# PE idle matmuls and a ScalarE share of the gain multiply in the first-half input stage; new token split, in-place gain and output stores in the final FFN tail

A Trainium2 kernel in Tile, reviewed for correctness before it was run.

## The reference

~~~python
import jax, jax.numpy as jnp
from jax import lax
import numpy as np
D_MODEL = 1024
BATCH = 1
SEQ = 1024
DEPTH = 2
DEC_BATCH = 8
DEC_SEQ = 4
PAST_LEN = 8192
PAGE_SIZE = 128
RET_HEADS = 4
RET_QK_DIM = D_MODEL // RET_HEADS
RET_V_DIM = 2 * RET_QK_DIM
RET_QK_W = RET_HEADS * RET_QK_DIM
RET_V_W = RET_HEADS * RET_V_DIM
RET_CHUNK = 128
RET_ROPE_THETA = 10000.0
SWA_HEAD_DIM = 64
SWA_Q_HEADS = D_MODEL // SWA_HEAD_DIM
SWA_KV_HEADS = 4
SWA_GROUP = SWA_Q_HEADS // SWA_KV_HEADS
WINDOW = 128
SWA_BLOCK = WINDOW
ROPE_THETA = 500000.0
ROT_DIM = SWA_HEAD_DIM // 4
D_FF = 4 * D_MODEL
EPS = 1e-6
NEG = -1e30
kernel_name = "yoco_retention_swa_sink_decoder_step"
def rms_norm(x, g):
    xf = x.astype(jnp.float32)
    y = xf * lax.rsqrt(jnp.mean(xf * xf, axis=-1, keepdims=True) + EPS)
    return y.astype(x.dtype) * g.astype(x.dtype)
def rope(x, pos, inv_freq):
    half = inv_freq.shape[0]
    rot = 2 * half
    ang = pos[:, None] * inv_freq[None, :]
    cos = jnp.cos(ang)[None, :, None, :].astype(x.dtype)
    sin = jnp.sin(ang)[None, :, None, :].astype(x.dtype)
    x1 = x[..., :half]
    x2 = x[..., half:rot]
    return jnp.concatenate([x1 * cos - x2 * sin, x2 * cos + x1 * sin, x[..., rot:]], axis=-1)
def ret_inv_freq():
    return 1.0 / (RET_ROPE_THETA ** jnp.linspace(0.0, 1.0, RET_QK_DIM // 2, dtype=jnp.float32))
def partial_inv_freq():
    half = ROT_DIM // 2
    return ROPE_THETA ** (-jnp.arange(half, dtype=jnp.float32) / half)
def retention_chunkwise(q, k, v, state0, chunk):
    B, T, H, dk = q.shape
    n = T // chunk
    log_g = jnp.log1p(-jnp.exp2(-5.0 - jnp.arange(H, dtype=jnp.float32)))
    idx = jnp.arange(chunk, dtype=jnp.float32)
    rel = idx[:, None] - idx[None, :]
    intra = jnp.where(rel[None] >= 0, jnp.exp(log_g[:, None, None] * jnp.maximum(rel, 0.0)[None]), 0.0)
    q_decay = jnp.exp(log_g[:, None] * (idx[None, :] + 1.0))
    k_decay = jnp.exp(log_g[:, None] * (chunk - 1.0 - idx[None, :]))
    chunk_decay = jnp.exp(log_g * chunk)[None, :, None, None]
    def to_chunks(a):
        return jnp.moveaxis(a.reshape(B, n, chunk, H, a.shape[-1]), 1, 0)
    def step(S, qkv):
        qc, kc, vc = qkv
        sc = jnp.einsum('bihd,bjhd->bhij', qc, kc) * intra[None]
        o = jnp.einsum('bhij,bjhe->bihe', sc, vc)
        o = o + jnp.einsum('bihd,hi,bhde->bihe', qc, q_decay, S)
        S = chunk_decay * S + jnp.einsum('bjhd,hj,bjhe->bhde', kc, k_decay, vc)
        return S, o
    S, o = lax.scan(step, state0, (to_chunks(q), to_chunks(k), to_chunks(v)))
    o = jnp.moveaxis(o, 0, 1).reshape(B, T, H, v.shape[-1])
    return o, S
def retention_layer(h, pos, state0, g_pre, w_in, w_out, g_post):
    B, T, _ = h.shape
    x = rms_norm(h, g_pre)
    proj = x @ w_in
    q = proj[..., :RET_QK_W].reshape(B, T, RET_HEADS, RET_QK_DIM)
    k = proj[..., RET_QK_W:2 * RET_QK_W].reshape(B, T, RET_HEADS, RET_QK_DIM)
    v = proj[..., 2 * RET_QK_W:2 * RET_QK_W + RET_V_W].reshape(B, T, RET_HEADS, RET_V_DIM)
    gate = proj[..., 2 * RET_QK_W + RET_V_W:]
    inv = ret_inv_freq()
    q = rope(q, pos, inv)
    k = rope(k, pos, inv) * (RET_QK_DIM ** -0.5)
    chunk = RET_CHUNK if T % RET_CHUNK == 0 else T
    o, S = retention_chunkwise(q.astype(jnp.float32), k.astype(jnp.float32),
                               v.astype(jnp.float32), state0.astype(jnp.float32), chunk)
    o = o * lax.rsqrt(jnp.mean(o * o, axis=-1, keepdims=True) + EPS)
    o = o.astype(h.dtype).reshape(B, T, RET_V_W) * jax.nn.silu(gate)
    return h + rms_norm(o @ w_out, g_post), S
def shared_kv(h, pos, g_kv, w_kv):
    B, T, _ = h.shape
    kv = (rms_norm(h, g_kv) @ w_kv).reshape(B, T, 2, SWA_KV_HEADS, SWA_HEAD_DIM)
    k = rope(kv[:, :, 0], pos, partial_inv_freq())
    return k, kv[:, :, 1]
def sink_attention(q, k, v, qpos, kpos, sinks):
    s = jnp.einsum('bnqkgd,bnskd->bnkgqs', q, k).astype(jnp.float32) * (SWA_HEAD_DIM ** -0.5)
    rel = qpos[:, :, None] - kpos[:, None, :]
    ok = (rel >= 0) & (rel < WINDOW) & (kpos[:, None, :] >= 0)
    s = jnp.where(ok[None, :, None, None], s, NEG)
    sk = sinks.astype(jnp.float32).reshape(SWA_KV_HEADS, SWA_GROUP)[None, None, :, :, None, None]
    sk = jnp.broadcast_to(sk, s.shape[:-1] + (1,))
    p = jax.nn.softmax(jnp.concatenate([s, sk], axis=-1), axis=-1)[..., :-1]
    return jnp.einsum('bnkgqs,bnskd->bnqkgd', p.astype(v.dtype), v)
def attend_prompt(q, k, v, sinks):
    B, T, H, hd = q.shape
    n = T // SWA_BLOCK
    qb = q.reshape(B, n, SWA_BLOCK, SWA_KV_HEADS, SWA_GROUP, hd)
    def band(a):
        ab = a.reshape(B, n, SWA_BLOCK, SWA_KV_HEADS, hd)
        prev = jnp.concatenate([jnp.zeros_like(ab[:, :1]), ab[:, :-1]], axis=1)
        return jnp.concatenate([prev, ab], axis=2)
    qpos = jnp.arange(T, dtype=jnp.int32).reshape(n, SWA_BLOCK)
    kpos = (jnp.arange(n, dtype=jnp.int32)[:, None] - 1) * SWA_BLOCK + jnp.arange(2 * SWA_BLOCK, dtype=jnp.int32)[None]
    o = sink_attention(qb, band(k), band(v), qpos, kpos, sinks)
    return o.reshape(B, T, H * hd)
def attend_sample(q, k_all, v_all, sinks, q_start):
    B, T, H, hd = q.shape
    S = k_all.shape[1]
    qpos = (q_start + jnp.arange(T, dtype=jnp.int32))[None]
    kpos = (q_start - (S - T) + jnp.arange(S, dtype=jnp.int32))[None]
    o = sink_attention(q.reshape(B, 1, T, SWA_KV_HEADS, SWA_GROUP, hd), k_all[:, None], v_all[:, None],
                       qpos, kpos, sinks)
    return o.reshape(B, T, H * hd)
def swa_layer(h, pos, attend, g_pre, w_q, w_o, g_post):
    B, T, _ = h.shape
    q = (rms_norm(h, g_pre) @ w_q).reshape(B, T, SWA_Q_HEADS, SWA_HEAD_DIM)
    q = rope(q, pos, partial_inv_freq())
    o = attend(q)
    return h + rms_norm(o @ w_o, g_post)
def ffn(h, g_pre, w1, w2, g_post):
    u = jax.nn.relu(rms_norm(h, g_pre) @ w1)
    return h + rms_norm((u * u) @ w2, g_post)
def setup_inputs(seed: int = 0) -> dict:
    key = jax.random.key(seed)
    ks = jax.random.split(key, 24)
    n_a = DEPTH // 2
    n_b = DEPTH - n_a
    w_cache = min(WINDOW, PAST_LEN)
    def nrm(k, shape, scale):
        return jax.random.normal(k, shape, jnp.float32) * scale
    def gain(k, shape):
        return 1.0 + 0.05 * jax.random.normal(k, shape, jnp.float32)
    w_in_width = 2 * RET_QK_W + 2 * RET_V_W
    kv_shape = (DEC_BATCH, w_cache, SWA_KV_HEADS, SWA_HEAD_DIM)
    return {
        "x_prompt": nrm(ks[0], (BATCH, SEQ, D_MODEL), 1.0),
        "x_sample": nrm(ks[1], (DEC_BATCH, DEC_SEQ, D_MODEL), 1.0),
        "state_ret": nrm(ks[2], (n_a, DEC_BATCH, RET_HEADS, RET_QK_DIM, RET_V_DIM), 0.5),
        "cache_k_win": nrm(ks[3], kv_shape, 1.0),
        "cache_v_win": nrm(ks[4], kv_shape, 1.0),
        "ret_norm_pre": gain(ks[5], (n_a, D_MODEL)),
        "ret_w_in": nrm(ks[6], (n_a, D_MODEL, w_in_width), D_MODEL ** -0.5),
        "ret_w_out": nrm(ks[7], (n_a, RET_V_W, D_MODEL), RET_V_W ** -0.5),
        "ret_norm_post": gain(ks[8], (n_a, D_MODEL)),
        "kv_norm": gain(ks[9], (D_MODEL,)),
        "w_kv": nrm(ks[10], (D_MODEL, 2 * SWA_KV_HEADS * SWA_HEAD_DIM), D_MODEL ** -0.5),
        "swa_norm_pre": gain(ks[11], (n_b, D_MODEL)),
        "swa_w_q": nrm(ks[12], (n_b, D_MODEL, SWA_Q_HEADS * SWA_HEAD_DIM), D_MODEL ** -0.5),
        "swa_sinks": nrm(ks[13], (n_b, SWA_Q_HEADS), 1.0),
        "swa_w_o": nrm(ks[14], (n_b, SWA_Q_HEADS * SWA_HEAD_DIM, D_MODEL), (SWA_Q_HEADS * SWA_HEAD_DIM) ** -0.5),
        "swa_norm_post": gain(ks[15], (n_b, D_MODEL)),
        "ffn_norm_pre": gain(ks[16], (DEPTH, D_MODEL)),
        "ffn_w1": nrm(ks[17], (DEPTH, D_MODEL, D_FF), D_MODEL ** -0.5),
        "ffn_w2": nrm(ks[18], (DEPTH, D_FF, D_MODEL), D_FF ** -0.5),
        "ffn_norm_post": gain(ks[19], (DEPTH, D_MODEL)),
    }
def reference(x_prompt, x_sample, state_ret, cache_k_win, cache_v_win,
              ret_norm_pre, ret_w_in, ret_w_out, ret_norm_post,
              kv_norm, w_kv,
              swa_norm_pre, swa_w_q, swa_sinks, swa_w_o, swa_norm_post,
              ffn_norm_pre, ffn_w1, ffn_w2, ffn_norm_post):
    n_a = DEPTH // 2
    def trunk(h, pos, ret_state0, make_attend):
        ret_states = []
        k = v = None
        attend = None
        for l in range(DEPTH):
            if l < n_a:
                h, S = retention_layer(h, pos, ret_state0[l], ret_norm_pre[l], ret_w_in[l],
                                       ret_w_out[l], ret_norm_post[l])
                ret_states.append(S)
            else:
                if l == n_a:
                    k, v = shared_kv(h, pos, kv_norm, w_kv)
                    attend = make_attend(k, v)
                b = l - n_a
                h = swa_layer(h, pos, functools_partial(attend, swa_sinks[b]), swa_norm_pre[b],
                              swa_w_q[b], swa_w_o[b], swa_norm_post[b])
            h = ffn(h, ffn_norm_pre[l], ffn_w1[l], ffn_w2[l], ffn_norm_post[l])
        return h, jnp.stack(ret_states), k, v
    def functools_partial(attend, sinks):
        return lambda q: attend(q, sinks)
    B_p, T_p, _ = x_prompt.shape
    pos_p = jnp.arange(T_p, dtype=jnp.float32)
    zero_state = jnp.zeros((n_a, B_p, RET_HEADS, RET_QK_DIM, RET_V_DIM), jnp.float32)
    y_prompt, state_ret_p, k_p, v_p = trunk(
        x_prompt, pos_p, zero_state,
        lambda k, v: (lambda q, sinks: attend_prompt(q, k, v, sinks)))
    w_p = min(WINDOW, T_p)
    k_win_p = k_p[:, T_p - w_p:]
    v_win_p = v_p[:, T_p - w_p:]
    B_s, T_s, _ = x_sample.shape
    pos_s = PAST_LEN + jnp.arange(T_s, dtype=jnp.float32)
    w_s = cache_k_win.shape[1]
    kv_all = {}
    def make_attend_sample(k, v):
        kv_all['k'] = jnp.concatenate([cache_k_win.astype(k.dtype), k], axis=1)
        kv_all['v'] = jnp.concatenate([cache_v_win.astype(v.dtype), v], axis=1)
        return lambda q, sinks: attend_sample(q, kv_all['k'], kv_all['v'], sinks, PAST_LEN)
    y_sample, state_ret_s, _, _ = trunk(x_sample, pos_s, state_ret, make_attend_sample)
    k_win_s = kv_all['k'][:, T_s:T_s + w_s]
    v_win_s = kv_all['v'][:, T_s:T_s + w_s]
    return (y_prompt, y_sample, state_ret_p, state_ret_s, k_win_p, v_win_p, k_win_s, v_win_s)
_drawn_inputs = setup_inputs
def setup_inputs(seed=0):
    import zlib
    import numpy as np
    out = dict(_drawn_inputs(seed))
    spreads = {}
    factors = {'swa_sinks': 5.181}
    for name, (base, spread) in spreads.items():
        noise = np.random.default_rng([zlib.crc32(name.encode()), seed]).standard_normal(out[name].shape)
        drawn = base * np.exp(spread * noise) if base else spread * noise
        out[name] = __import__('jax').numpy.asarray(drawn.astype(out[name].dtype))
    for name, factor in factors.items():
        out[name] = (out[name] * factor).astype(out[name].dtype)
    return out
~~~

## The kernel before

This version passed the check below.

Parts that the change does not touch are left out, as marked.

~~~python
from contextlib import ExitStack
import numpy as np
import concourse.bass as bass
import concourse.tile as tile
from concourse import mybir
from concourse._compat import with_exitstack
F32 = mybir.dt.float32
F32R = mybir.dt.float32r
I32 = mybir.dt.int32
U32 = mybir.dt.uint32
AF = mybir.ActivationFunctionType
ALU = mybir.AluOpType
PSUM = bass.MemoryType.PSUM
DRAM = bass.MemoryType.DRAM
P = 128
D = 1024
KT = D // P
SEQ = 1024
DB, DS = 8, 4
NS = DB * DS
PAST = 8192
RH, RK, RV = 4, 256, 512
HD, QH, KVH = 64, 16, 4
WIN = 128
DFF = 4096
EPS = 1e-6
NEG = -1e30
HC = 512
CH = 256
TT = [HC, HC + NS]
TM = HC + NS
PIECES = [[(0, 512)], [(0, 272), (272, 272)]]
RANGES = [[(0, 256), (256, 512)], [(0, 272), (272, 544)]]
FB = 512
NFB = DFF // FB
def _const_tables():
    f = np.float32
    pos = np.concatenate([np.arange(SEQ, dtype=f),
                          np.tile(f(PAST) + np.arange(DS, dtype=f), DB)])
# ... lines 40 to 77 left out
    trig = np.zeros((P, 2, 9, half), f)
    for i, tab in enumerate((pc, ps)):
        full = np.zeros((half, 9 * P), f)
        full[:, :pos.size] = tab
# ... lines 82 to 103 left out
def body(ctx, tc,
# ... lines 105 to 109 left out
         c_mcur, c_mt, c_amask, c_esel,
         y_prompt, y_sample, state_ret_p, state_ret_s, k_win_p, v_win_p, k_win_s, v_win_s):
    nc = tc.nc
    V, S, G, T = nc.vector, nc.scalar, nc.gpsimd, nc.tensor
# ... lines 114 to 116 left out
    cp = ctx.enter_context(tc.tile_pool(name="cp", bufs=1))
    wp = ctx.enter_context(tc.tile_pool(name="wp", bufs=1))
    xp = ctx.enter_context(tc.tile_pool(name="xp", bufs=1))
    yp = ctx.enter_context(tc.tile_pool(name="yp", bufs=1))
    npool = ctx.enter_context(tc.tile_pool(name="npool", bufs=1))
    banks = [ExitStack(), None]
    ctx.callback(lambda: banks[0].close())
    def bank_pool(name):
        banks[0].close()
        banks[1] = banks[0].enter_context(tc.tile_pool(name=name, bufs=1, space=PSUM))
    bank_pool("pp")
    dp = ctx.enter_context(tc.tile_pool(name="dp", bufs=1, space=DRAM))
    def mmps():
        return banks[1].tile([P, 512], F32, tag="mm", bufs=4, name="mm")
    def auxps():
        return banks[1].tile([P, 512], F32, tag="aux", bufs=4, name="aux")
    def x4(dt=F32R):
        return xp.tile([P, 4, TM], dt, tag="x4", bufs=13, name="x4")
    def yt(w=TM, dt=F32):
        return yp.tile([P, w], dt, tag="y", bufs=16, name="y")
    def nt(w=272, dt=F32):
        return npool.tile([P, w], dt, tag="n", bufs=11, name="n")
    WB = 3
    RATES = {'vg': (1.445, 1.54), 'core': (1.95, 3.135), 'cl': 6.936, 'x': 1.76, 'n1': 3.38, 'rp': 1.549, 'f0': 0.9, 's7': 1.25, 'nf0': 3.7, 'nf1': 2.9, 'at0': 2.6, 'wo0': 2.6, 'lt0': 2.6, 'at1': 3.8, 'smp': 3.8, 'wo1': 3.8, 'lt1': 3.8, 'fo': 0.9, 'warm': 8, 'w0': 5}
# ... lines 141 to 153 left out
    def tick(n=1.0):
        if pace[2]:
            return
        if sides:
            rate = sides[0][1]
            pace[1] += n * (pace[0] if rate is None else RATES[rate])
        while pace[1] >= 1.0:
            pace[1] -= 1.0
            advance()
    def drain():
        while sides:
            advance()
    def run(gen):
        for _ in gen:
            pass
    epsc = cp.tile([P, 1], F32, name="epsc")
    V.memset(epsc, EPS)
    warm = cp.tile([P, 1], F32, name="warm")
    S.activation(out=warm, in_=epsc, func=AF.Abs_reciprocal_sqrt)
    zero = nt(256)
    V.memset(zero, 0.0)
    wps = auxps()
    for _ in range(RATES["warm"]):
        T.matmul(wps[:, :256], lhsT=zero[:, :P], rhs=zero, start=True, stop=True)
    csm = cp.tile([P, c_small.shape[1]], F32, name="csm")
    nc.scalar.dma_start(out=csm, in_=c_small)
    ident = csm[:, 0:P]
    o_ = P
    kdec = csm[:, o_ + 1:o_ + 9]
    kdec_s = csm[:, o_ + 9:o_ + 13]
    bm = csm[:, o_ + 13:o_ + 21]
    onesd = cp.tile([P, P], F32R, name="onesd")
    gall = cp.tile([P, 72], F32, name="gall")
    gsrcs = [ret_norm_pre[0], ret_norm_post[0], kv_norm, swa_norm_pre[0], swa_norm_post[0], ffn_norm_pre[0],
             ffn_norm_pre[1], ffn_norm_post[0], ffn_norm_post[1]]
    g_first = cp.tile([P, KT], F32, name="g_first")
    cp.tile([P, 8], F32, name="even")
    def gains(i0, i1, eng):
        grow = nt(P)[:8 * (i1 - i0)]
        for i in range(i0, i1):
            eng.dma_start(out=grow[8 * (i - i0):8 * (i - i0) + 8], in_=gsrcs[i].rearrange("(k p) -> k p", p=P))
        yield
        gps = auxps()
        d = slice(8 * i0, 8 * i1)
        n = 8 * (i1 - i0)
        T.transpose(gps[:, :n], grow, ident[:n, :n])
        V.tensor_scalar(out=gall[:, d], in0=gps[:, :n], scalar1=-0.5, scalar2=None, op0=ALU.mult)
        if i0 == 0:
            V.tensor_copy(out=gall[:, 16:32], in_=gps[:, 16:32])
            S.copy(out=onesd, in_=csm[:, o_:o_ + 1].to_broadcast([P, P]))
        yield
    g_rpre, g_rpost, g_kv, g_spre, g_spost, g_f0, g_f1, g_fp0, g_fp1 = (gall[:, 8 * i:8 * i + 8] for i in range(9))
    hD = [dp.tile([P, KT, TT[i]], F32, name=f"hD{i}", tag=f"hD{i}") for i in range(2)]
    uD = [dp.tile([P, DFF // P, TT[i]], F32, name=f"uD{i}", tag=f"uD{i}") for i in range(2)]
    sA = [dp.tile([P, 2, RV], F32, name=f"sA{h}", tag=f"sA{h}") for h in range(RH)]
    def rsqrt(src, y, t, m, eps, scale):
        V.tensor_scalar(out=m, in0=src, scalar1=scale, scalar2=eps, op0=ALU.mult, op1=ALU.add)
        V.tensor_scalar(out=t.bitcast(I32), in0=m.bitcast(I32), scalar1=1, scalar2=None,
                        op0=ALU.logical_shift_right)
# ... lines 213 to 219 left out
    def norm_r(get, w):
        acc = nt()[:, :w]
        S.activation(out=acc, in_=get(0), func=AF.Square)
        for k in range(1, KT):
            sq = nt()[:, :w]
            S.activation(out=sq, in_=get(k), func=AF.Square)
            V.tensor_tensor(out=acc, in0=acc, in1=sq, op=ALU.add)
            if k == 4:
                yield
        hi, lo = nt(dt=F32R)[:, :w], nt(dt=F32R)[:, :w]
        S.copy(out=hi, in_=acc)
        V.tensor_tensor(out=lo, in0=acc, in1=f32(hi), op=ALU.subtract)
        yield
        st = auxps()[:, :w]
        T.matmul(st, lhsT=onesd, rhs=hi, start=True, stop=False)
        T.matmul(st, lhsT=onesd, rhs=lo, start=False, stop=True)
        y0, t = nt()[:, :w], nt()[:, :w]
        S.activation(out=y0, in_=st, func=AF.Abs_reciprocal_sqrt, bias=epsc)
        V.tensor_tensor(out=t, in0=y0, in1=y0, op=ALU.mult)
        V.scalar_tensor_tensor(out=t, in0=st, scalar=EPS, in1=t, op0=ALU.add, op1=ALU.mult)
        V.scalar_tensor_tensor(out=t, in0=t, scalar=3.0, in1=y0, op0=ALU.subtract, op1=ALU.mult)
        return t
    class Parts(list):
        def __init__(self, hi=None, lo=None):
            if hi:
# ... lines 245 to 250 left out
    class Quarters:
        def __init__(self, half, xs):
            s = self.s = RANGES[half][0][1]
            (h0, h1), (l0, l1) = xs.hi, xs.lo
            self.f = {}
            for n, h, l, o in (("A11", h0, l0, 0), ("A12", h1, l1, 0), ("A21", h0, l0, s), ("A22", h1, l1, s)):
                self.f[n] = (h[:, :, o:o + s], l[:, :, o:o + s])
        def build(self):
# ... lines 259 to 269 left out
            def minus(r, q, b):
                bh, bl = f[b]
                V.scalar_tensor_tensor(out=r, in0=q, scalar=-1.0, in1=f32(bh), op0=ALU.mult, op1=ALU.subtract)
                V.tensor_tensor(out=r, in0=r, in1=f32(bl), op=ALU.subtract)
            def cut(n, r):
                h, l = f[n]
                S.copy(out=h, in_=r)
# ... lines 277 to 294 left out
    class Seven:
# ... lines 296 to 300 left out
        def prep(self):
            raw, f = self.raw, self.f
            b11, b21, b12, b22 = raw[:, 0, 0:4], raw[:, 0, 4:8], raw[:, 1, 0:4], raw[:, 1, 4:8]
            def pair():
                return [wp.tile([P, 1024], F32R, tag=g, bufs=WB, name=g).rearrange("p (k c) -> p k c", k=8)
# ... lines 306 to 344 left out
    def seven(xq, wq, after):
        s = xq.s
        pool = banks[1]
        p1 = pool.tile([P, 512], F32, tag="p1", name="p1")[:, :s]
        px = pool.tile([P, 2, 512], F32, tag="px", name="px")[:, :, :s]
        py = pool.tile([P, 3, 512], F32, tag="py", name="py")[:, :, :s]
        p4 = pool.tile([P, 512], F32, tag="p4", name="p4")[:, :s]
# ... lines 352 to 356 left out
        def prod(ps, a, b):
            A, B = xq.rows(a), wq.rows(b)
# ... lines 359 to 378 left out
    def range_tile(w):
        return x4(F32).rearrange("p a b -> p (a b)")[:, :KT * w].rearrange("p (k c) -> p k c", k=KT)
    def norms(half, y=None, post=None, spill=True, keep=False, xs=None, pre=None):
        for c0, c1 in RANGES[half]:
            w = c1 - c0
            h = range_tile(w)
            G.dma_start(out=h, in_=hD[half][:, :, c0:c1])
            if y is not None:
# ... lines 387 to 394 left out
                if spill:
                    G.dma_start(out=hD[half][:, :, c0:c1], in_=h)
            if xs is not None:
                rb = yield from norm_r(lambda k: h[:, k], w)
                yield
                for k in range(KT):
                    tmp = nt()[:, :w]
                    V.scalar_tensor_tensor(out=tmp, in0=h[:, k], scalar=-0.5 if pre is None else pre[:, k:k + 1],
                                           in1=rb, op0=ALU.mult, op1=ALU.mult)
                    S.copy(out=xs[k][0][:, c0:c1], in_=tmp)
                    V.tensor_tensor(out=xs[k][1][:, c0:c1], in0=tmp, in1=f32(xs[k][0][:, c0:c1]), op=ALU.subtract)
                    if k % 4 == 3:
                        yield
    def load_w(src, kt, cols, by_k=False, gain=None, own=False):
        nk, w = (kt // 2, cols) if by_k else (kt, cols // 2)
        out = []
        for i in range(2):
            raw = wp.tile([P, 1024], F32, tag="wraw", bufs=2, name="wraw")
            rv = raw.rearrange("p (k c) -> p k c", c=w)
            part = src[i * nk * P:(i + 1) * nk * P] if by_k else src[:, i * w:(i + 1) * w]
            nc.sync.dma_start(out=rv, in_=part.rearrange("(k p) c -> p k c", p=P))
            if own:
                both = x4().rearrange("p a b -> p (a b)")
                hi, lo = both[:, :1024], both[:, 1024:2048]
            else:
                hi = wp.tile([P, 1024], F32R, tag="whi", bufs=WB, name="whi")
                lo = wp.tile([P, 1024], F32R, tag="wlo", bufs=WB, name="wlo")
# ... lines 422 to 426 left out
            else:
                for k in range(nk):
                    gk = gain[:, i * nk + k:i * nk + k + 1] if by_k else gain[:, k:k + 1]
                    S.activation(out=hv[:, k], in_=rv[:, k], func=AF.Copy, scale=gk)
                    V.scalar_tensor_tensor(out=lv[:, k], in0=rv[:, k], scalar=gk, in1=f32(hv[:, k]),
                                           op0=ALU.mult, op1=ALU.subtract)
# ... lines 433 to 442 left out
    def proj_fm(wb, m, xs, pcs):
        ps = [mmps() for _ in pcs]
        n = len(xs)
        for k in range(n):
            for i, (a, b) in enumerate(passes(wb(k, m), xs[k])):
                for p_, (o, w) in zip(ps, pcs):
                    T.matmul(p_[:, :w], lhsT=a, rhs=b[:, o:o + w],
                             start=(k == 0 and i == 0), stop=(k == n - 1 and i == 2))
            if k % 2:
                tick(2 * sum(w for _, w in pcs) / 4096)
        return [(p_[:, :w], o, w) for p_, (o, w) in zip(ps, pcs)]
    def acc_out(y, m, first, res):
        for ps, o, w in res:
# ... lines 456 to 459 left out
    def x_load(half, c, xt=None):
# ... lines 461 to 463 left out
        if c < 4:
            src = x_prompt[0, half * HC + c * P:half * HC + (c + 1) * P]
        else:
            src = x_sample.rearrange("b t d -> (b t) d")
        nc.sync.dma_start(out=xv, in_=src.rearrange("t (a f) -> t a f", a=2))
        return xt, xv, n
    def x_transpose(xv, q, n):
        ps = auxps()
        for k in range(4):
            T.transpose(ps[:, k * P:k * P + n], xv[:, q, k * P:(k + 1) * P], ident[:n, :n])
        return ps.rearrange("p (k t) -> p k t", k=4)[:, :, :n]
    def x_first(xs, rp):
        loads = [x_load(0, c) for c in range(2)]
        for c in range(4):
            if c == 2:
                loads += [x_load(0, c) for c in range(2, 4)]
            xt, xv, _ = loads[c]
            xn = xt[:, 2:4, :512]
            ss, y0, t = (npool.tile([P, 4], F32, tag=f"sm{i}", bufs=2, name="sm")[:, :1] for i in range(3))
            S.activation(out=xn, in_=xv, func=AF.Square, accum_out=ss)
            V.tensor_scalar(out=ss, in0=ss, scalar1=1.0 / D, scalar2=EPS, op0=ALU.mult, op1=ALU.add)
            S.activation(out=y0, in_=ss, func=AF.Abs_reciprocal_sqrt)
            V.tensor_tensor(out=t, in0=y0, in1=y0, op=ALU.mult)
            V.tensor_tensor(out=t, in0=ss, in1=t, op=ALU.mult)
            V.scalar_tensor_tensor(out=t, in0=t, scalar=3.0, in1=y0, op0=ALU.subtract, op1=ALU.mult)
            V.tensor_scalar(out=xn, in0=xv, scalar1=t, scalar2=-0.5, op0=ALU.mult, op1=ALU.mult)
            yield loads
            for q in range(2):
                pv = x_transpose(xn, q, P)
                d = slice(c * P, (c + 1) * P)
                tmp = rp.tile([P, 512], F32, tag="ob", bufs=3, name="xg").rearrange("p (k t) -> p k t", k=4)
                V.tensor_tensor(out=tmp, in0=pv, in1=g_first[:, 4 * q:4 * q + 4].unsqueeze(2).to_broadcast([P, 4, P]),
                                op=ALU.mult)
                S.copy(out=xs[q][0][:, :, d], in_=tmp)
                V.tensor_tensor(out=xs[q][1][:, :, d], in0=tmp, in1=f32(xs[q][0][:, :, d]), op=ALU.subtract)
            yield
    def x_store(half, loads=None):
        own = None if loads else [x4(F32) for _ in range(2)]
        for c in range(4 + half):
            xt, xv, n = loads[c] if loads else x_load(half, c, own[c % 2])
            for q in range(2):
                pv = x_transpose(xv, q, n)
                st = xt[:, 2 + q, :512].rearrange("p (k t) -> p k t", k=4)[:, :, :n]
                (S.copy if q else V.tensor_copy)(out=st, in_=pv)
                G.dma_start(out=hD[half][:, 4 * q:4 * q + 4, c * P:c * P + n], in_=st)
            yield
    def group_sum(out, ps, n, pool, tag, bufs):
        for i in range(1, n):
            t = pool.tile([NS, 512], F32, tag=tag, bufs=bufs, name="gsum")
            S.copy(out=t, in_=ps[i * NS:(i + 1) * NS])
            V.tensor_tensor(out=out, in0=ps[:NS] if i == 1 else out, in1=t, op=ALU.add)
    def sample_cols(xs, pool):
        t = pool.tile([P, KT, 2 * NS], F32R, tag="xsm", name="xsm")
        for k in range(KT):
            for i in range(2):
                (S.copy if i else V.tensor_copy)(out=t[:, k, i * NS:(i + 1) * NS], in_=f32(xs[k][i][:, HC:TM]))
        return t
    class Ret:
        def __init__(self, half, xs, rp):
# ... lines 523 to 525 left out
            self.cosT = rp.tile([P, TM], F32, tag="cosT", name="cosT")
            self.sinT = rp.tile([P, TM], F32, tag="sinT", name="sinT")
            nc.scalar.dma_start(out=self.cosT[:, :t_], in_=c_rcos[:, half * HC:half * HC + t_])
            nc.scalar.dma_start(out=self.sinT[:, :t_], in_=c_rsin[:, half * HC:half * HC + t_])
            self.y = None
            self.xsm = sample_cols(xs, rp) if half else None
        def qk_w(self, h, which):
            return load_w(ret_w_in[0][:, which * D + h * RK:which * D + (h + 1) * RK], KT, RK)
        def qk(self, h, pcs=None, first=None):
# ... lines 535 to 537 left out
            for which in range(2):
# ... lines 539 to 543 left out
                q0, q1 = yt(), yt()
                for (a, o, w), (b, _, _) in zip(r0, r1):
                    for s0 in range(0, w, 272):
                        s1 = min(w, s0 + 272)
                        c_, s_ = cosT[:, o + s0:o + s1], sinT[:, o + s0:o + s1]
                        d = slice(o + s0, o + s1)
                        aa, bb = a[:, s0:s1], b[:, s0:s1]
                        n = s1 - s0
                        t1, t2 = nt()[:, :n], nt()[:, :n]
                        V.tensor_tensor(out=t1, in0=aa, in1=c_, op=ALU.mult)
                        V.tensor_tensor(out=t2, in0=bb, in1=s_, op=ALU.mult)
                        V.tensor_tensor(out=q0[:, d], in0=t1, in1=t2, op=ALU.subtract)
                        t1, t2 = nt()[:, :n], nt()[:, :n]
                        V.tensor_tensor(out=t1, in0=bb, in1=c_, op=ALU.mult)
                        V.tensor_tensor(out=t2, in0=aa, in1=s_, op=ALU.mult)
                        V.tensor_tensor(out=q1[:, d], in0=t1, in1=t2, op=ALU.add)
                res.append((q0, q1))
            return res
        def v(self, h):
            half, xs, rp = self.half, self.xs, self.rp
            c0 = 2 * D + h * RV
            ps = [mmps() for _ in range(4)] + ([auxps()] if half else [])
            for hf in range(2):
                wb = load_w(ret_w_in[0][hf * 512:(hf + 1) * 512, c0:c0 + RV], 4, RV, by_k=True)
                for kk in range(4):
                    k = 4 * hf + kk
                    for c in range(len(ps)):
                        if c < 4:
                            prods = passes(tuple(x[:, c * P:(c + 1) * P] for x in xs[k]), wb(kk))
                        else:
                            prods = [(self.xsm[:, k], b) for b in wb(kk)]
                        for i, (a, b) in enumerate(prods):
                            T.matmul(ps[c][:a.shape[1]], lhsT=a, rhs=b, start=(k == 0 and i == 0),
                                     stop=(k == KT - 1 and i == len(prods) - 1))
                    tick(0.5)
            vs = []
            vl = x4()
            for c in range(len(ps)):
# ... lines 582 to 587 left out
                v = rp.tile([NS, RV], F32, tag="ob", bufs=3, name="v4")
                vst = rp.tile([P, RV], F32R, tag="vst", name="vst")
# ... lines 590 to 596 left out
        def g(self, h):
            c0 = 2 * D + RH * RV + h * RV
            sg = x4(F32)
            for j in range(2):
# ... lines 601 to 605 left out
        def gate_out(self, o_list, chunks, sg, og):
            rp = self.rp
            ss = npool.tile([P, 8], F32, tag="oss", bufs=2, name="oss")
            rows = P if chunks[0] < 4 else NS
            n = len(chunks)
            for i, ps in enumerate(o_list):
                junk = rp.tile([P, RV], F32, tag="ob", bufs=3, name="junk")
                S.activation(out=junk[:rows], in_=ps[:rows], func=AF.Square, accum_out=ss[:rows, i:i + 1])
            rs = [npool.tile([P, 8], F32, tag=f"rs{i}", bufs=2, name="rs")[:rows, :n] for i in range(3)]
            r = rsqrt(ss[:rows, :n], rs[0], rs[1], rs[2], EPS, 1.0 / RV)
            obs = []
            for i, (ps, c) in enumerate(zip(o_list, chunks)):
                ob = rp.tile([P, RV], F32, tag="ob", bufs=3, name="ob")
# ... lines 619 to 626 left out
                pr = rp.tile([P, RV], F32, tag="ob", bufs=3, name="pr").rearrange("p (m t) -> p m t", m=4)
# ... lines 628 to 631 left out
        def core(self, h, qk, vs, sg, og):
# ... lines 633 to 635 left out
            dt = rp.tile([P, 3 * P], F32, tag="dt", name="dt")
            G.dma_start(out=dt, in_=c_dtab[:, h * 3 * P:(h + 1) * 3 * P])
            qdec = rp.tile([P, CH], F32, tag="qdec", name="qdec")
            G.dma_start(out=qdec, in_=c_qdec[:, h * CH:(h + 1) * CH])
            sa = rp.tile([P, 2, RV], F32, tag="sa", name="sa")
            if half:
                G.dma_start(out=sa, in_=sA[h])
            sth = rp.tile([P, 2, 3 * P], F32R, tag="sth", name="sth")
            stl = rp.tile([P, 2, 3 * P], F32R, tag="stl", name="stl")
            for c in range(2):
# ... lines 646 to 651 left out
                s = rp.tile([P, 3 * P], F32, tag="ob", bufs=3, name="s")
# ... lines 653 to 730 left out
        def sample_pre(self, h, qq, kk):
# ... lines 732 to 735 left out
            sm_t = rp.tile([NS, NS], F32, tag="smt", name="smt")
            G.dma_start(out=sm_t, in_=c_smask[:, h * NS:(h + 1) * NS])
            qm = rp.tile([P, 2, DB, NS], F32, tag="qm", name="qm")
# ... lines 739 to 746 left out
            sTs = rp.tile([P, NS], F32R, tag="sTs", name="sTs")
# ... lines 748 to 754 left out
            ks = rp.tile([NS, RK], F32, tag="ob", bufs=3, name="ks")
            V.tensor_scalar(out=ks, in0=ps[:NS, :RK], scalar1=kdec_s[:NS, h:h + 1], scalar2=None, op0=ALU.mult)
            kh = rp.tile([NS, RK], F32R, tag="ob", bufs=3, name="kh")
            S.copy(out=kh, in_=ks)
            kst = rp.tile([P, RK], F32, tag="kst", name="kst")
# ... lines 760 to 764 left out
        def sample_core(self, h, smp, vst, sg, og):
# ... lines 766 to 793 left out
            osum = rp.tile([NS, RV], F32, tag="ob", bufs=3, name="osum")
# ... lines 795 to 804 left out
    class Ffn:
# ... lines 806 to 821 left out
        def up7(self, i, wq, nxt):
# ... lines 823 to 828 left out
            d = c.rearrange("p (a b) t -> p a b t", b=2)[:, :, 0, :t_]
            S.activation(out=d, in_=d, func=AF.Relu)
            S.activation(out=d, in_=d, func=AF.Square)
            G.dma_start(out=uD[self.half][:, 2 * i:2 * i + 2], in_=d)
        def ups7(self, a, b):
# ... lines 834 to 851 left out
            if b == 2 * NFB:
                self.cut(0)
            self.xq = self.st = None
        def fetch(self, j):
# ... lines 856 to 858 left out
            self.parts[j] = (hi, lo)
        def cut(self, j):
            t_ = TT[self.half]
            hi, lo = (t[:, :, :t_] for t in self.parts[j])
# ... lines 863 to 871 left out
        def ups(self, a, b):
            for i in range(a, b):
# ... lines 874 to 876 left out
                elif i == 2 * NFB - 2:
                    self.cut(0)
        def downs(self, sizes):
            j0 = 0
            for c, n in enumerate(sizes):
                js = range(j0, j0 + n)
                ahead = [j for j in range(j0 + n, j0 + n + (sizes[c + 1] if c + 1 < len(sizes) else 1)) if j < NFB]
                for j in js:
                    if j not in self.parts:
                        self.fetch(j)
                        self.cut(j)
                us = self.take(js)
                rows = ffn_w2[self.l][j0 * FB:(j0 + n) * FB]
# ... lines 890 to 892 left out
                for nb in range(D // step):
                    wb = load_w(rows[:, nb * step:(nb + 1) * step], 4 * n, step)
                    for m in range(step // P):
                        mm_ = nb * (step // P) + m
                        if mm_ < len(ahead):
                            self.fetch(ahead[mm_])
                        if 4 <= mm_ < 4 + len(ahead):
                            self.cut(ahead[mm_ - 4])
                        acc_out(self.y, mm_, c == 0, proj_fm(wb, m, us, self.pcs))
                j0 += n
    def store_out(y, half, pool):
        for c in range(4 + half):
            n = P if c < 4 else NS
            for q in range(2):
                ps = auxps()
                for k in range(4):
                    T.transpose(ps[:n, k * P:(k + 1) * P], y[4 * q + k][:, c * P:c * P + n], ident)
                ot = pool.tile([P, 512], F32, tag="sel", bufs=2, name="ot")
                S.copy(out=ot[:n], in_=ps[:n])
                cs = slice(q * 512, (q + 1) * 512)
                if c < 4:
                    dst = y_prompt[0, half * HC + c * P:half * HC + (c + 1) * P, cs]
                else:
                    dst = y_sample.rearrange("b t d -> (b t) d")[:, cs]
                nc.sync.dma_start(out=dst, in_=ot[:n])
            yield
    def token_chunks(r):
        c0, c1 = RANGES[1][r]
        cut = [c0, 96, 192, c1] if r == 0 else [c0, 392, HC, c1]
        return list(zip(cut, cut[1:]))
    def tokens_of_h():
        ts = [x4(F32) for _ in range(3)]
        out = [ts[i // 2][:, 2 * (i % 2):2 * (i % 2) + 2, :512] for i in range(6)]
        for r, (c0, c1) in enumerate(RANGES[1]):
            h = range_tile(c1 - c0)
            G.dma_start(out=h, in_=hD[1][:, :, c0:c1])
            for i, (t0, t1) in enumerate(token_chunks(r)):
                yield out
                for q in range(2):
                    ps = auxps()
                    for k in range(4):
                        T.transpose(ps[:t1 - t0, k * P:(k + 1) * P], h[:, 4 * q + k, t0 - c0:t1 - c0], ident)
                    (S.copy if q else V.tensor_copy)(out=out[3 * r + i][:t1 - t0, q], in_=ps[:t1 - t0])
        yield out
    def finish(f, hT):
        us = f.take([NFB - 1])
        wb = [load_w(ffn_w2[f.l][(NFB - 1) * FB:, j * 512:(j + 1) * 512], 4, 512, own=True) for j in range(2)]
        y = f.y
        def turn(st, m):
            c0, yg, outs, chunks = st["c0"], st["yg"], st["outs"], st["chunks"]
            for (t0, t1), o in zip(chunks, outs):
                T.transpose(o[m // 4][:t1 - t0, m % 4 * P:(m % 4 + 1) * P], yg[:, m, t0 - c0:t1 - c0], ident)
        def close(st):
            ps = mmps()
            for i, (t0, t1) in enumerate(st["chunks"]):
                T.matmul(ps[:t1 - t0, i:i + 1], lhsT=st["acc"][:, t0 - st["c0"]:t1 - st["c0"]], rhs=csm[:, o_:o_ + 1],
                         start=True, stop=True)
            for i, (t0, t1) in enumerate(st["chunks"]):
                n = t1 - t0
                y0, t = (npool.tile([P, 4], F32, tag=f"sm{j}", bufs=2, name="sm")[:n, :1] for j in range(2))
                S.activation(out=y0, in_=ps[:n, i:i + 1], func=AF.Abs_reciprocal_sqrt, bias=epsc[:n])
                V.tensor_tensor(out=t, in0=y0, in1=y0, op=ALU.mult)
                V.scalar_tensor_tensor(out=t, in0=ps[:n, i:i + 1], scalar=EPS, in1=t, op0=ALU.add, op1=ALU.mult)
                V.scalar_tensor_tensor(out=t, in0=t, scalar=3.0, in1=y0, op0=ALU.subtract, op1=ALU.mult)
                ht = hT[st["i0"] + i]
                for q in range(2):
                    V.scalar_tensor_tensor(out=ht[:n, q], in0=st["outs"][i][q][:n], scalar=t, in1=ht[:n, q],
                                           op0=ALU.mult, op1=ALU.add)
                if t0 < HC:
                    dst = y_prompt[0, HC + t0:HC + t1]
                else:
                    dst = y_sample.rearrange("b t d -> (b t) d")
                (nc.sync, nc.scalar)[i % 2].dma_start(out=dst.rearrange("t (a c) -> t a c", a=2), in_=ht[:n])
        prev = None
        for r, (c0, c1) in enumerate(RANGES[1]):
            w = c1 - c0
            st = dict(c0=c0, chunks=token_chunks(r), yg=range_tile(w), i0=3 * r, acc=nt()[:, :w])
            for m in range(KT):
                acc_out(y, m, False, proj_fm(wb[m // 4], m % 4, us, [(c0, w)]))
                ym = y[m][:, c0:c1]
                S.activation(out=st["yg"][:, m], in_=ym, func=AF.Copy, scale=g_fp1[:, m:m + 1])
                sq = st["acc"] if m == 0 else nt()[:, :w]
                S.activation(out=sq, in_=ym, func=AF.Square)
                if m:
                    V.tensor_tensor(out=st["acc"], in0=st["acc"], in1=sq, op=ALU.add)
                if m == 1 and prev:
                    close(prev)
                if m == 3:
                    banks = [auxps() for _ in range(4)] + [mmps() for _ in range(2)]
                    st["outs"] = [banks[2 * i:2 * i + 2] for i in range(3)]
                    turn(st, 0)
                if m > 3:
                    turn(st, m - 3)
            for m in range(5, KT):
                turn(st, m)
            prev = st
        close(prev)
    class Swa:
        def __init__(self, half, xs, sp, prev):
            self.half, self.xs, self.sp, self.prev = half, xs, sp, prev
            self.t_, self.pcs = TT[half], PIECES[half]
            self.q = []
            self.k = []
            self.xsm = sample_cols(xs, sp) if half else None
            self.qsm = sp.tile([P, 2, 4, NS], F32, tag="qsm", name="qsm") if half else None
        def rope(self, x, n, cs):
            r = x.shape[0]
            c_ = trig[:r, 0, cs].unsqueeze(2).to_broadcast([r, cs.stop - cs.start, n, 8])
            s_ = trig[:r, 1, cs].unsqueeze(2).to_broadcast([r, cs.stop - cs.start, n, 8])
            x1, x2 = x[:, :, :, 0:8], x[:, :, :, 8:16]
            w = (cs.stop - cs.start) * n * 8
            t = [nt()[:r, :w].rearrange("p (c h d) -> p c h d", h=n, d=8) for _ in range(4)]
            V.tensor_tensor(out=t[0], in0=x1, in1=c_, op=ALU.mult)
            V.tensor_tensor(out=t[1], in0=x2, in1=s_, op=ALU.mult)
# ... lines 1007 to 1010 left out
        def tok_proj(self, w, c0, gain, nv):
            half, sp, xs = self.half, self.sp, self.xs
            ps = [mmps() for _ in range(4)] + ([auxps()] if half else [])
            for hf in range(2):
                wb = load_w(w[hf * 512:(hf + 1) * 512, c0:c0 + 512], 4, 512, by_k=True,
                            gain=gain[:, 4 * hf:4 * hf + 4])
                for kk in range(4):
                    k = 4 * hf + kk
                    for c in range(len(ps)):
                        if c < 4:
                            prods = passes(tuple(x[:, c * P:(c + 1) * P] for x in xs[k]), wb(kk))
                        else:
                            prods = [(self.xsm[:, k], b) for b in wb(kk)]
                        for i, (a, b) in enumerate(prods):
                            T.matmul(ps[c][:a.shape[1]], lhsT=a, rhs=b, start=(k == 0 and i == 0),
                                     stop=(k == KT - 1 and i == len(prods) - 1))
                    tick(0.5)
            st = x4(F32)
            nr = 512 - nv
            for c in range(4):
                S.copy(out=st[:, c, :nr], in_=ps[c][:, :nr])
                if nv:
                    v = sp.tile([P, nv], F32, tag="v", bufs=5, name="v")
                    S.copy(out=v, in_=ps[c][:, nr:])
                    self.v.append(v)
            self.rope(st[:, :, :nr].rearrange("p c (h d) -> p c h d", d=64), nr // 64, slice(4 * half, 4 * half + 4))
            ss = None
            if half:
                ss = sp.tile([NS, 512], F32, tag="smp", name="smp")
                group_sum(ss, ps[4], 2, sp, "pc", 1)
                self.rope(ss[:, :nr].rearrange("p (c h d) -> p c h d", c=1, d=64), nr // 64, slice(8, 9))
            return st, ss
        def transposed(self, st, m):
            ps = auxps()
            for c in range(4):
                T.transpose(ps[:, c * P:(c + 1) * P], st[:, c, m * P:(m + 1) * P], ident)
            return ps
        def transposed_s(self, ss, n):
            ps = auxps()
            for m in range(n):
                T.transpose(ps[:, m * NS:(m + 1) * NS], ss[:, m * P:(m + 1) * P], ident[:NS, :NS])
            return ps
        def kv(self):
# ... lines 1054 to 1056 left out
            for j in range(2):
                ps = self.transposed(st, j)
                for e in range(2):
                    a = slice(e * 64, e * 64 + 64)
                    b = slice(64 - e * 64, 128 - e * 64)
                    kh, kl = yt(HC, F32R), yt(HC, F32R)
                    S.copy(out=kh[a], in_=ps[a])
                    V.tensor_tensor(out=kl[a], in0=ps[a], in1=f32(kh[a]), op=ALU.subtract)
# ... lines 1065 to 1067 left out
            if not half:
                self.kprev = []
                for g in range(KVH):
                    pr = []
                    for i in range(2):
                        kc = sp.tile([P, P], F32R, tag=f"kprev{g}_{i}", name="kprev")
                        V.tensor_copy(out=kc, in_=f32(self.k[g][i][:, HC - P:]))
                        pr.append(kc)
                    self.kprev.append(pr)
            else:
                vs = sp.tile([NS, 256], F32, tag="vs", name="vs")
# ... lines 1079 to 1081 left out
                self.knew = sp.tile([P, 2, NS], F32, tag="knew", name="knew")
# ... lines 1083 to 1122 left out
        def att1(self, g, c):
# ... lines 1124 to 1144 left out
            sel = sp.tile([P, 4, P], F32, tag="sel", bufs=2, name="sel")
# ... lines 1146 to 1154 left out
        def att2(self, g, c, sel):
            sp, qs = self.sp, self.q[g]
            first = (self.half == 0 and c == 0)
            if g == 0 and not first:
                self.vdiff = sp.tile([P, 256], F32, tag="vdiff", bufs=2, name="vdiff")
# ... lines 1160 to 1164 left out
            pc = sp.tile([P, 4, P], F32, tag="pc", bufs=1, name="pc")
            V.tensor_tensor(out=pc, in0=tv, in1=mt.unsqueeze(1).to_broadcast([P, 4, P]), op=ALU.mult)
            if not first:
                pr = sp.tile([P, 4, P], F32, tag="pr", bufs=1, name="pr")
# ... lines 1169 to 1183 left out
        def attend_sample(self, am, skr):
# ... lines 1185 to 1201 left out
            for r in range(4):
# ... lines 1203 to 1220 left out
                sel = sp.tile([P, 1, W2], F32, tag="sel", bufs=2, name="ssel")
# ... lines 1222 to 1272 left out
    def softmax(sel, n, w, sink, rows):
        mx, nm, es, den = (npool.tile([P, 4], F32, tag=f"sm{i}", bufs=2, name="sm")[:rows, :n] for i in range(4))
# ... lines 1275 to 1297 left out
    CHUNKS = [1, 2, 2, 2, 1]
    with tc.tile_pool(name="rp", bufs=1) as rp:
# ... lines 1300 to 1350 left out
    with tc.tile_pool(name="sp", bufs=1) as sp:
        trig = sp.tile([P, 2, 9, 8], F32, name="trig")
        G.dma_start(out=trig, in_=c_trig.rearrange("p (a c d) -> p a c d", a=2, c=9))
        mcur = sp.tile([P, P], I32, name="mcur")
        G.dma_start(out=mcur, in_=c_mcur)
        mt = sp.tile([P, P], F32, name="mt")
        G.dma_start(out=mt, in_=c_mt)
        sink_b = sp.tile([P, QH], F32, name="sink_b")
        G.dma_start(out=sink_b, in_=swa_sinks.to_broadcast([P, QH]))
        am = sp.tile([P, 4, P + NS], I32, name="am")
# ... lines 1361 to 1367 left out
        skr = sp.tile([P, 1], F32, name="skr")
# ... lines 1369 to 1406 left out
_INS = ['x_prompt', 'x_sample', 'state_ret', 'cache_k_win', 'cache_v_win',
# ... lines 1408 to 1410 left out
_OUTS = [((1, SEQ, D), 'float32'), ((DB, DS, D), 'float32'),
# ... lines 1412 to 1414 left out
def kernel(**inputs):
# ... lines 1416 to 1421 left out
    for name, a in data.items():
        a = np.ascontiguousarray(a)
        arrays[f"in_{name}_dram"] = a
        args.append(nc.dram_tensor(f"in_{name}_dram", a.shape, mybir.dt.from_np(a.dtype), kind="ExternalInput").ap())
    for i, (shape, dtype) in enumerate(_OUTS):
        dt = mybir.dt.from_np(np.dtype(dtype))
        args.append(nc.dram_tensor(f"out_{i}_dram", shape, dt, kind="ExternalOutput").ap())
# ... lines 1429 to 1433 left out
~~~

## The change

The change keeps the tensor engine busy between the first input chunks by issuing four zero matmuls after each of the first three. It also moves half of the first gain multiply from VectorE to ScalarE. In the tail it replaces the 272/272 token split and its six uneven chunks with 288/256 and five chunks, so the last range needs only two token chunks and four PSUM banks. The post-norm gain is applied to `y` in place, which removes the separate `yg` tiles, and the chunk that straddles prompt and sample is stored with separate DMAs per column half.

~~~diff
--- before.py
+++ after.py
@@ -172,10 +172,12 @@
     S.activation(out=warm, in_=epsc, func=AF.Abs_reciprocal_sqrt)
     zero = nt(256)
     V.memset(zero, 0.0)
     wps = auxps()
-    for _ in range(RATES["warm"]):
-        T.matmul(wps[:, :256], lhsT=zero[:, :P], rhs=zero, start=True, stop=True)
+    def idle(n):
+        for _ in range(n):
+            T.matmul(wps[:, :256], lhsT=zero[:, :P], rhs=zero, start=True, stop=True)
+    idle(RATES["warm"])
     csm = cp.tile([P, c_small.shape[1]], F32, name="csm")
     nc.scalar.dma_start(out=csm, in_=c_small)
     ident = csm[:, 0:P]
     o_ = P
@@ -491,12 +493,18 @@
             for q in range(2):
                 pv = x_transpose(xn, q, P)
                 d = slice(c * P, (c + 1) * P)
                 tmp = rp.tile([P, 512], F32, tag="ob", bufs=3, name="xg").rearrange("p (k t) -> p k t", k=4)
-                V.tensor_tensor(out=tmp, in0=pv, in1=g_first[:, 4 * q:4 * q + 4].unsqueeze(2).to_broadcast([P, 4, P]),
-                                op=ALU.mult)
+                if q:
+                    for k in range(4):
+                        S.activation(out=tmp[:, k], in_=pv[:, k], func=AF.Copy, scale=g_first[:, 4 + k:5 + k])
+                else:
+                    V.tensor_tensor(out=tmp, in0=pv, in1=g_first[:, 0:4].unsqueeze(2).to_broadcast([P, 4, P]),
+                                    op=ALU.mult)
                 S.copy(out=xs[q][0][:, :, d], in_=tmp)
                 V.tensor_tensor(out=xs[q][1][:, :, d], in0=tmp, in1=f32(xs[q][0][:, :, d]), op=ALU.subtract)
+            if c < 3:
+                idle(4)
             yield
     def x_store(half, loads=None):
         own = None if loads else [x4(F32) for _ in range(2)]
         for c in range(4 + half):
@@ -915,34 +923,31 @@
                 else:
                     dst = y_sample.rearrange("b t d -> (b t) d")[:, cs]
                 nc.sync.dma_start(out=dst, in_=ot[:n])
             yield
-    def token_chunks(r):
-        c0, c1 = RANGES[1][r]
-        cut = [c0, 96, 192, c1] if r == 0 else [c0, 392, HC, c1]
-        return list(zip(cut, cut[1:]))
+    ENDS = [[(0, 96), (96, 192), (192, 288)], [(288, 416), (416, 544)]]
     def tokens_of_h():
         ts = [x4(F32) for _ in range(3)]
         out = [ts[i // 2][:, 2 * (i % 2):2 * (i % 2) + 2, :512] for i in range(6)]
-        for r, (c0, c1) in enumerate(RANGES[1]):
-            h = range_tile(c1 - c0)
-            G.dma_start(out=h, in_=hD[1][:, :, c0:c1])
-            for i, (t0, t1) in enumerate(token_chunks(r)):
-                yield out
-                for q in range(2):
-                    ps = auxps()
-                    for k in range(4):
-                        T.transpose(ps[:t1 - t0, k * P:(k + 1) * P], h[:, 4 * q + k, t0 - c0:t1 - c0], ident)
-                    (S.copy if q else V.tensor_copy)(out=out[3 * r + i][:t1 - t0, q], in_=ps[:t1 - t0])
+        for i, (t0, t1) in enumerate(sum(ENDS, [])):
+            n = t1 - t0
+            h = range_tile(n)
+            G.dma_start(out=h, in_=hD[1][:, :, t0:t1])
+            yield out
+            for q in range(2):
+                ps = auxps()
+                for k in range(4):
+                    T.transpose(ps[:n, k * P:(k + 1) * P], h[:, 4 * q + k], ident)
+                (S.copy if q else V.tensor_copy)(out=out[i][:n, q], in_=ps[:n])
         yield out
     def finish(f, hT):
         us = f.take([NFB - 1])
         wb = [load_w(ffn_w2[f.l][(NFB - 1) * FB:, j * 512:(j + 1) * 512], 4, 512, own=True) for j in range(2)]
         y = f.y
         def turn(st, m):
-            c0, yg, outs, chunks = st["c0"], st["yg"], st["outs"], st["chunks"]
+            outs, chunks = st["outs"], st["chunks"]
             for (t0, t1), o in zip(chunks, outs):
-                T.transpose(o[m // 4][:t1 - t0, m % 4 * P:(m % 4 + 1) * P], yg[:, m, t0 - c0:t1 - c0], ident)
+                T.transpose(o[m // 4][:t1 - t0, m % 4 * P:(m % 4 + 1) * P], y[m][:, t0:t1], ident)
         def close(st):
             ps = mmps()
             for i, (t0, t1) in enumerate(st["chunks"]):
                 T.matmul(ps[:t1 - t0, i:i + 1], lhsT=st["acc"][:, t0 - st["c0"]:t1 - st["c0"]], rhs=csm[:, o_:o_ + 1],
@@ -957,30 +962,33 @@
                 ht = hT[st["i0"] + i]
                 for q in range(2):
                     V.scalar_tensor_tensor(out=ht[:n, q], in0=st["outs"][i][q][:n], scalar=t, in1=ht[:n, q],
                                            op0=ALU.mult, op1=ALU.add)
-                if t0 < HC:
-                    dst = y_prompt[0, HC + t0:HC + t1]
-                else:
-                    dst = y_sample.rearrange("b t d -> (b t) d")
-                (nc.sync, nc.scalar)[i % 2].dma_start(out=dst.rearrange("t (a c) -> t a c", a=2), in_=ht[:n])
+                    if t1 > HC:
+                        cs = slice(q * 512, (q + 1) * 512)
+                        nc.sync.dma_start(out=y_prompt[0, HC + t0:2 * HC, cs], in_=ht[:HC - t0, q])
+                        nc.scalar.dma_start(out=y_sample.rearrange("b t d -> (b t) d")[:, cs], in_=ht[HC - t0:n, q])
+                if t1 <= HC:
+                    (nc.sync, nc.scalar)[i % 2].dma_start(
+                        out=y_prompt[0, HC + t0:HC + t1].rearrange("t (a c) -> t a c", a=2), in_=ht[:n])
         prev = None
-        for r, (c0, c1) in enumerate(RANGES[1]):
+        for r, chunks in enumerate(ENDS):
+            c0, c1 = chunks[0][0], chunks[-1][1]
             w = c1 - c0
-            st = dict(c0=c0, chunks=token_chunks(r), yg=range_tile(w), i0=3 * r, acc=nt()[:, :w])
+            st = dict(c0=c0, chunks=chunks, i0=3 * r, acc=nt(288)[:, :w])
             for m in range(KT):
                 acc_out(y, m, False, proj_fm(wb[m // 4], m % 4, us, [(c0, w)]))
                 ym = y[m][:, c0:c1]
-                S.activation(out=st["yg"][:, m], in_=ym, func=AF.Copy, scale=g_fp1[:, m:m + 1])
-                sq = st["acc"] if m == 0 else nt()[:, :w]
+                sq = st["acc"] if m == 0 else nt(288)[:, :w]
                 S.activation(out=sq, in_=ym, func=AF.Square)
+                S.activation(out=ym, in_=ym, func=AF.Copy, scale=g_fp1[:, m:m + 1])
                 if m:
                     V.tensor_tensor(out=st["acc"], in0=st["acc"], in1=sq, op=ALU.add)
                 if m == 1 and prev:
                     close(prev)
                 if m == 3:
-                    banks = [auxps() for _ in range(4)] + [mmps() for _ in range(2)]
-                    st["outs"] = [banks[2 * i:2 * i + 2] for i in range(3)]
+                    banks = [auxps() for _ in range(4)] + [mmps() for _ in range(2 * len(chunks) - 4)]
+                    st["outs"] = [banks[2 * i:2 * i + 2] for i in range(len(chunks))]
                     turn(st, 0)
                 if m > 3:
                     turn(st, m - 3)
             for m in range(5, KT):
~~~

## The check

The check is the build for the chip, then a run in the instruction-level simulator with its race detector on. The run must end, and the outputs must be finite and agree with the reference within bounds. The ways it can end:

A. it passes
B. a data race: two accesses to the same memory (SBUF, PSUM or DRAM) that nothing orders, a PSUM bank conflict among them
C. a semaphore race: a wait that different increments can meet, or an increment or clear that is not ordered with a wait and can change what the wait sees
D. deadlock or hang: instructions wait on each other for ever, whether the build finds the cycle, the simulator stops, or the run times out
E. NaN or inf turns up in an output or on the way
F. wrong values: finite, but they differ from the reference by more than the check allows
G. a read of memory that was never written or still holds another tile's data, or an access out of bounds
H. the build refuses the kernel: no space, an operand or instruction that the hardware rules do not allow, or a check of the builder such as low-precision accumulation
I. the chip stops the program with an error

## The review, before the run

**PSUM tile `wps` and SBUF tile `zero`, now long-lived.** `idle(4)` in `x_first` writes `wps` again after other `aux` tiles have come and gone. A tile keeps its slot until all its accessors are done, so `wps` holds one of the four `aux` slots until the call at `c == 2`.
- `x_transpose` has one `aux` tile live at a time in program order, and `gains` adds one, so three slots are enough.
- `zero` holds one of the eleven `n` slots. `gains` needs one and the rope code two at a time.
- `bank_pool` is called with "pp" before `wps`. `x_first` is the first input stage, before any use of `seven`, so the pool should still be open.
- All idle matmuls run on the tensor engine with `start=True, stop=True`, and nothing reads `wps`.
- The hidden driver of `x_first` would have to hold three more `aux` tiles at once to deadlock.

**Gain on ScalarE.** For `q == 1`, `scale=g_first[:, 4 + k:5 + k]` selects columns 4 to 7, the same ones the broadcast used. `AF.Copy` with a per-partition scale is already used in `load_w`. All four slices of `tmp` are written before `S.copy` reads it.

**Chunk indices.** `ENDS` covers 0–288 and 288–544 with no gap.
- `i0=3 * r` gives `hT` indices 0–2 and 3–4, which matches the flat order in `tokens_of_h`. Six views exist and five are used.
- `range_tile(n)` needs 8·128 = 1024 of 2176 elements. The 288-wide range no longer calls it, and 8·288 would not have fitted.
- At most one `h` is live across a yield, as before, so `x4` pressure does not rise. `finish` drops two `x4` tiles.
- The read of `hD[1][:, :, 192:288]` crosses the old 272 boundary. Both ranges were spilled by the norms that fed this FFN, and DRAM tile dependencies are tracked.

**In-place `y`.** `Square` reads `ym` before `S.activation(out=ym, in_=ym, func=AF.Copy, ...)`, both on ScalarE, so `acc` sums unscaled squares. The FFN code already has in-place activations.
- `turn` reads `y[m][:, t0:t1]` after the scaling, and Tile tracks that dependency.
- The second range adds only into columns 288–543, so no scaled column is accumulated into again.
- `y` comes from `yt()`, fp32 by default, which matches `ident` and the PSUM output.

**PSUM in `finish`.** Range 0 takes 4 `aux` and 2·3−4 = 2 `mm`, leaving two `mm` for `proj_fm`. `close(prev)` at `m == 1` of range 1 makes three `mm` live and then frees the old banks. Range 1 takes its 4 `aux` at `m == 3`, after that, and 2·2−4 = 0 `mm`. A 288-column product fits a bank. Each output bank receives four 128-column transposes, so its 512 columns are all written before `close` reads them.

**Stores.** For (416, 544), `HC - t0` is 96.
- Prompt rows 928–1023 come from partitions 0–95, and 32 sample rows come from partitions 96–127.
- Each DMA follows the write of its own `q`.
- The other four chunks end at or before 512 and take the whole-row store. Destinations are disjoint.

**SBUF space.** This place deserves the least trust. `nt(288)` raises the slot size of tag `n` from 1088 to 1152 bytes. At 32-byte padding that is 11·64 = 704 bytes more per partition, and nothing if slots pad to 128.
- `x4` takes 113152, `y` 34816, `w*` 32768 and `n` 11968. With small tiles the base is about 195 KB.
- The visible `rp` tiles add about 30.7 KB and the `sp` tiles about 30 KB.
- The total is near 225.5 KB of 229376 bytes. The version that passed already exceeds 208 KiB, so the limit in force must be higher. Roughly 3.9 KB would remain against 704 bytes, less whatever the DMA scratch, other reserves and hidden tiles use.

**Numerics.** Scaling `y` before the transpose is the same product as the former `yg`. The post-norm mean uses the same `csm` column.

Chances: A 0.88, B 0.01, C 0.01, D 0.03, E 0.005, F 0.015, G 0.01, H 0.035, I 0.005.
Forecast: A.

## The result

The version passed the check. It also gave the right result on a Trainium2 chip.

## Why

The version passed in the simulator and on a chip. No earlier try and no run with a part left out is shown, so each point below rests on the code, and each slip named is not run.

**In-place gain.** `S.activation(out=sq, in_=ym, func=AF.Square)` comes before `S.activation(out=ym, in_=ym, func=AF.Copy, scale=g_fp1[:, m:m + 1])`. The second writes what the first reads, so Tile keeps that order and `acc` sums squares of unscaled values. Swapping the two lines would put the gain into the mean and give finite but wrong outputs.

`turn` reads `y[m][:, t0:t1]` after the scaling, with `turn(st, m - 3)` in the loop and a last loop from 5. The transposes therefore carry the same product that `yg` used to carry.

**Ranges and accumulation.** `acc_out` in the second range adds only into columns 288 to 543, because `c0, c1 = chunks[0][0], chunks[-1][1]`. An overlap with the first range would have added a raw product to columns that already hold the gain. The ranges meet at 288 with neither gap nor overlap.

**PSUM counts.** The first range takes four `aux` tiles and 2·3−4 = 2 `mm` tiles. That leaves two `mm` slots for `proj_fm`.
- In the second range, `close(prev)` at `m == 1` reads the old output banks. The four new `aux` tiles come at `m == 3`, later in code order, so they can take the freed slots.
- The second range needs 2·2−4 = 0 further `mm` tiles.
- If `close(prev)` stood after `turn(st, 0)` at `m == 3`, the first writes of the new `aux` tiles would wait for banks whose last reader comes later in the code.

**Widths.** `nt(288)` is needed for `acc` and `sq`, because the default is 272. A 288-column product stays under the 512 columns of a bank. `range_tile` would not hold 288 columns: 8·288 = 2304 against 2176. Dropping `yg` makes the 288 split possible, and `tokens_of_h` now asks only for 8·96 or 8·128.

**Straddling chunk.** For (416, 544), `HC - t0` is 96. Partitions 0 to 95 go to prompt rows 928 to 1023, and partitions 96 to 127 go to the 32 sample rows. The old store tested `t0 < HC` and would have addressed this chunk whole to `y_prompt`, as rows 928 to 1055, past its last row 1023. The new code tests `t1 > HC` and stores each column half after its own `V.scalar_tensor_tensor`.

**Idle matmuls.** `wps` is written first by `idle(RATES["warm"])` and last by the `idle(4)` that follows chunk 2. It holds one of four `aux` slots between them, and `zero` holds one of eleven `n` slots. `x_transpose` takes one `aux` tile at a time, so slots remain. Code between the two that kept four more `aux` tiles live at once would have waited on `wps`, the earlier holder. Nothing reads `wps`, so its contents do not matter.

**ScalarE gain.** Columns `4 + k` for k from 0 to 3 are the columns the broadcast used when `q` is 1. All four slices are written before `S.copy` reads `tmp`.

**Not settled.** The code that drives `x_first` and `tokens_of_h` is left out. How many tiles are live beside theirs, and where the spill of `hD[1]` stands, follow only from the pass. The pass also shows that the 704 extra bytes of tag `n` fit, if slots pad to 32 bytes, but not with what margin.

## On a chip

The chip run gave the right result, so for that run correctness is not left open. What a simulator pass cannot show is whether `idle(4)` keeps the PE clock up: the Trainium skill's page "TensorE: Matmul & The Clock Gate" describes a free-running activity window whose phase varies from run to run. No timing of either version is shown.

## The review in hindsight

The forecast was right. One step it rests on is the PSUM count in `finish`: "Range 1 takes its 4 `aux` at `m == 3`, after that, and 2·2−4 = 0 `mm`". It put the release by `close(prev)` before the new allocation in code order. The check that `Square` precedes the in-place `Copy` closed the main risk of wrong values, and the 96/32 partition split closed the stores.

The space estimate was named as the least trusted place. It rightly noted that the passing version was already above 208 KiB and compared the growth with what remained. The build then accepted it.

One point went unmentioned. `tokens_of_h` used to yield seven times (six chunks and a last one) and now yields six times. A driver that counted steps could have missed or overrun its end. That driver is left out, so only the run answers it.

## What to carry to other kernels

When a later stage begins to write a long-lived scratch tile again, count the slots it holds from its first write to its new last use, against every tile of that tag in between. When a buffer is replaced by an in-place update, check that every reader of the old value stands before the write, and that no later accumulation touches the updated columns. When a token split moves, recompute the width of each buffer, the bank count of each range and the destination of any chunk that straddles two outputs.
